# A change to a kernel

A Trainium2 kernel in Tile. Each change is traced through the code before it is run; then its result is given, and at the end why.

## The inputs

From the reference program:

~~~python
D_MODEL = 1024
BATCH = 1
SEQ = 512
DEPTH = 2
MEM_LEN = 256
MIX_WIDTH = D_MODEL
A_WIDTH = MIX_WIDTH // 2
HGRN_HEAD_DIM = 128
HGRN_HEADS = A_WIDTH // HGRN_HEAD_DIM
HGRN_CHUNK = 64
B_WIDTH = MIX_WIDTH - A_WIDTH
CONV_WIDTH = 31
C_WIDTH = MIX_WIDTH // 2
MOBA_HEAD_DIM = 64
MOBA_HEADS = C_WIDTH // MOBA_HEAD_DIM
MOBA_BLOCK = 256
MOBA_TOPK = 3
MOBA_QCHUNK = 64
D_WIDTH = MIX_WIDTH - C_WIDTH
SGU_CHUNK = 128
SGU_GROUPS = 4
SGU_GROUP_DIM = D_WIDTH // SGU_GROUPS
XA_HEADS = 4
XA_HEAD_DIM = D_MODEL // XA_HEADS
FFN_HIDDEN = ((-(-8 * D_MODEL // 3) + 255) // 256) * 256
EVEN_IN = 4 * A_WIDTH + 2 * B_WIDTH
ODD_IN = 3 * C_WIDTH + 2 * D_WIDTH
N_EVEN = (DEPTH + 1) // 2
N_ODD = DEPTH // 2
EPS = 1e-6
kernel_name = 'hybrid_hgrn2_conv_moba_sgu_trunk'
_first_inputs = setup_inputs
_narrow_inputs = setup_inputs
~~~

The reference program's inputs, by name, type and shape:

~~~text
x: float32 [1, 512, 1024]
mem: float32 [1, 256, 1024]
norm_mix: float32 [2, 1024]
norm_xattn: float32 [2, 1024]
norm_ffn: float32 [2, 1024]
mem_norm: float32 [1024]
final_norm: float32 [1024]
w_in_ab: float32 [1, 1024, 3072]
w_out_ab: float32 [1, 1024, 1024]
hgrn_lower_bounds: float32 [3, 512]
hgrn_out_norm: float32 [1, 512]
conv_dw_w: float32 [1, 31, 512]
conv_dw_b: float32 [1, 512]
conv_ln_g: float32 [1, 512]
conv_ln_b: float32 [1, 512]
w_in_cd: float32 [1, 1024, 2560]
w_out_cd: float32 [1, 1024, 1024]
sgu_ln_g: float32 [1, 512]
sgu_ln_b: float32 [1, 512]
sgu_w: float32 [1, 4, 128, 128]
sgu_b: float32 [1, 4, 128]
xa_wq: float32 [2, 1024, 1024]
xa_wkv: float32 [2, 1024, 2048]
xa_wo: float32 [2, 1024, 1024]
ffn_w_in: float32 [2, 1024, 5632]
ffn_w_out: float32 [2, 2816, 1024]
~~~

## The kernel

This version passes the check below. Parts that the changes do not touch are left out, as marked.

~~~python
from contextlib import ExitStack
import concourse.bass as bass
import concourse.tile as tile
from concourse import mybir
from concourse.masks import make_identity
from concourse._compat import with_exitstack
F32 = mybir.dt.float32
F32R = mybir.dt.float32r
I32 = mybir.dt.int32
AF = mybir.ActivationFunctionType
ALU = mybir.AluOpType
AX = mybir.AxisListType
P = 128
D = 1024
KT = D // P
T = 512
NT = T // P
MEM = 256
FH = 2816
HT = FH // P
EPS = 1e-6
NEG = -3.0e38
SLOTS = 68
class Trunk:
    def __init__(self, ctx, tc, a, out):
        self.tc, self.nc, self.a, self.out = tc, tc.nc, a, out
        self.n = 0
        self.streams = []
        pool = lambda name, bufs, **k: ctx.enter_context(tc.tile_pool(name=name, bufs=bufs, **k))
        self.const = pool("const", 1)
        self.resid = pool("resid", 1)
        self.big = pool("big", SLOTS)
        self.wraw = pool("wraw", 5)
        self.wsplit = pool("wsplit", 3)
        self.small = pool("small", 6)
        self.acc = pool("acc", 4, space=bass.MemoryType.PSUM)
        self.aux = pool("aux", 4, space=bass.MemoryType.PSUM)
    def uid(self, s):
        self.n += 1
        return f"{s}_{self.n}"
    def t(self, s, dt=F32):
        return self.big.tile([P, T], dt, tag="b", name=self.uid(s))
    def pair(self, s):
        return self.t(s + "h", F32R), self.t(s + "l", F32R)
    def pacc(self, s="acc"):
        return self.acc.tile([P, 512], F32, tag="acc", name=self.uid(s))
    def paux(self, s="aux"):
        return self.aux.tile([P, 512], F32, tag="aux", name=self.uid(s))
    def sm(self, s, n, dt=F32):
        return self.small.tile([P, n], dt, tag=f"s{n}", name=self.uid(s))
    def weave(self, stream):
        self.streams.append([stream, 0])
    def tick(self):
        for s in list(self.streams):
            if s[1]:
                s[1] -= 1
                continue
            try:
                s[1] = next(s[0]) or 0
            except StopIteration:
                self.streams.remove(s)
    def drain(self):
        while self.streams:
            self.tick()
    def mm3(self, out, lhs, rhs, start, stop):
        seq = ((lhs[0], rhs[0]), (lhs[0], rhs[1]), (lhs[1], rhs[0]))
        for i, (w, x) in enumerate(seq):
            self.nc.tensor.matmul(out, lhsT=w, rhs=x, start=start and i == 0, stop=stop and i == 2,
                                  skip_group_check=True)
    def mm(self, out, lhs, rhs, start=True, stop=True):
        self.nc.tensor.matmul(out, lhsT=lhs, rhs=rhs, start=start, stop=stop, skip_group_check=True)
    def split(self, src, hi, lo):
        self.nc.scalar.activation(hi, src, AF.Copy)
        self.nc.vector.tensor_sub(lo, src, hi.bitcast(F32))
    def unit(self, w, k0, nk, c0, nc_):
        nc = self.nc
        raw = self.wraw.tile([P, nk, nc_], F32, tag="wr", name=self.uid("wr"))
        nc.sync.dma_start(raw, w[k0 * P:(k0 + nk) * P, c0:c0 + nc_].rearrange("(k p) c -> p k c", p=P))
        hi = self.wsplit.tile([P, nk, nc_], F32R, tag="wh", name=self.uid("wh"))
        lo = self.wsplit.tile([P, nk, nc_], F32R, tag="wl", name=self.uid("wl"))
        self.split(raw, hi, lo)
        return hi, lo
    def proj_t(self, w, c0, acts, n=T, k0=0, order=None, accs=None, stop=True):
        begin = accs is None
        if begin:
            accs = [self.pacc("pt") for _ in range(2)]
        ks = order or list(range(len(acts)))
        groups = []
        for k in ks:
            if groups and len(groups[-1]) < 4 and groups[-1][-1] == k - 1:
                groups[-1].append(k)
            else:
                groups.append([k])
        for gi, g in enumerate(groups):
            hi, lo = self.unit(w, k0 + g[0], len(g), c0, 256)
            for m in range(2):
                for i, k in enumerate(g):
                    s = slice(m * P, (m + 1) * P)
                    self.mm3(accs[m][:, :n], (hi[:, i, s], lo[:, i, s]), acts[k],
                             start=begin and gi == 0 and i == 0,
                             stop=stop and gi == len(groups) - 1 and i == len(g) - 1)
                self.tick()
        return accs
    def proj_tok(self, w, c0, acts, nt=NT):
        accs = [self.pacc("pk") for _ in range(nt)]
        for u in range(len(acts) // 2):
# ... lines 107 to 116 left out
    def constants(self):
        nc, a, c = self.nc, self.a, self.const
        self.ident = c.tile([P, P], F32, name="ident")
        make_identity(nc, self.ident)
        rows = c.tile([P, P], F32, name="vec_rows")
        nc.vector.memset(rows, 0.0)
        self.col = {}
        at = 0
        for name, v in (("mix0", a["norm_mix"][0]), ("mix1", a["norm_mix"][1]),
                        ("xa0", a["norm_xattn"][0]), ("xa1", a["norm_xattn"][1]),
                        ("ffn0", a["norm_ffn"][0]), ("ffn1", a["norm_ffn"][1]),
                        ("mem", a["mem_norm"]), ("final", a["final_norm"]),
                        ("onorm", a["hgrn_out_norm"][0]), ("cb", a["conv_dw_b"][0]),
                        ("cg", a["conv_ln_g"][0]), ("cbeta", a["conv_ln_b"][0])):
            n = v.shape[0] // P
            nc.scalar.dma_start(rows[at:at + n], v.rearrange("(k p) -> k p", p=P))
            self.col[name] = at
            at += n
        vecs = c.tile([P, P], F32, name="vecs")
        ps = self.paux("vec")
        nc.tensor.transpose(ps[:, :P], rows, self.ident)
        nc.vector.tensor_copy(vecs, ps[:, :P])
        self.vecs = vecs
        crow = c.tile([P, P], F32, name="conv_rows")
        nc.vector.memset(crow, 0.0)
        nc.scalar.dma_start(crow[:124], a["conv_dw_w"][0].rearrange("k (i p) -> (k i) p", p=P))
        self.cw = c.tile([P, P], F32, name="cw")
        ps = self.paux("cvec")
        nc.tensor.transpose(ps[:, :P], crow, self.ident)
        nc.vector.tensor_copy(self.cw, ps[:, :P])
        def ones(name, v, n):
            o = c.tile([P, n], F32, name=name)
            nc.vector.memset(o, v)
            return o
        self.o1024 = ones("o1024", 1.0 / 1024, 1)
        self.o512 = ones("o512", 1.0 / 512, P)
        self.o128 = ones("o128", 1.0 / 128, 1)
        self.mhalf = ones("mhalf", -0.5, 4)
    def vcol(self, name, k):
        i = self.col[name] + k
        return self.vecs[:, i:i + 1]
    def hgrn_constants(self):
        nc, c, a = self.nc, self.const, self.a
        self.tri = c.tile([P, 4, P], F32, name="tri")
        nc.gpsimd.memset(self.tri, 1.0)
        nc.gpsimd.affine_select(out=self.tri, in_=self.tri, compare_op=ALU.is_ge, fill=0.0, base=0,
                                pattern=[[0, 4], [1, P]], channel_multiplier=-1)
        nc.gpsimd.memset(self.tri[0:64, :, 64:128], 0.0)
        self.rev = c.tile([P, P], F32, name="rev")
        nc.gpsimd.memset(self.rev, 1.0)
        nc.gpsimd.affine_select(out=self.rev, in_=self.rev, compare_op=ALU.is_ge, fill=0.0, base=-1,
                                pattern=[[-1, P]], channel_multiplier=1)
        nc.gpsimd.memset(self.rev[64:128, 0:64], 0.0)
        hb = [self.t("hb") for _ in range(3)]
        for i in range(3):
            nc.scalar.dma_start(hb[i], a["hgrn_lower_bounds"][i].partition_broadcast(P))
        m = self.t("hm")
        nc.vector.tensor_max(m, hb[0], hb[1])
        nc.vector.tensor_max(m, m, hb[2])
        for i in range(3):
            nc.vector.tensor_sub(hb[i], hb[i], m)
            nc.scalar.activation(hb[i], hb[i], AF.Exp)
        nc.vector.tensor_add(m, hb[0], hb[1])
        nc.vector.tensor_add(m, m, hb[2])
        nc.vector.reciprocal(m, m)
        self.lb = hb[0]
        nc.vector.tensor_mul(self.lb, hb[0], m)
        self.oml = hb[1]
        nc.vector.tensor_scalar(self.oml, self.lb, -1.0, 1.0, op0=ALU.mult, op1=ALU.add)
    def tok_rstd(self, ms, n, s):
        e, r = self.sm(s + "e", 4), self.sm(s + "r", 4)
        self.nc.vector.tensor_scalar(e[:, :n], ms, EPS, None, op0=ALU.add)
        self.nc.gpsimd.tensor_tensor(r[:, :n], e[:, :n], self.mhalf[:, :n], op=ALU.pow)
        return r
    def spread(self, r, n=NT):
        ps = self.paux("spread")
        for t in range(n):
            self.nc.tensor.transpose(ps[:, t * P:(t + 1) * P], r[:, t:t + 1].to_broadcast([P, P]), self.ident)
        return ps
    def colsum_tok(self, src, ones):
        ps = self.paux("cst")
        for t in range(NT):
            self.mm(ps[:, t:t + 1], src[:, t * P:(t + 1) * P], ones)
        return ps
    def x_part(self, k, src, g):
        nc = self.nc
        hi, lo = self.pair("xg")
        gc = self.vcol(g, k)
        nc.scalar.activation(hi, src, AF.Copy, scale=gc)
        nc.vector.scalar_tensor_tensor(lo, src, gc, hi.bitcast(F32), op0=ALU.mult, op1=ALU.subtract)
        self.square(k, src)
        self.xg[k] = (hi, lo)
    def square(self, k, src):
        nc = self.nc
        if k == 0 or self.ssum is None:
            self.ssum = self.t("ssum")
            nc.scalar.activation(self.ssum, src, AF.Square)
        else:
            sq = self.t("sq")
            nc.scalar.activation(sq, src, AF.Square)
            nc.gpsimd.tensor_add(self.ssum, self.ssum, sq)
    def new_x(self):
        self.xg = [None] * KT
        self.ssum = None
    def x_norm(self):
        ps = self.colsum_tok(self.ssum, self.o1024)
        self.r = self.tok_rstd(ps[:, :NT], NT, "xn")
        self.ssum = None
    def x_norm_bc(self):
        self.rb = self.t("rb")
        self.nc.vector.tensor_copy(self.rb, self.spread(self.r))
    def load_x(self):
        nc = self.nc
        x = self.a["x"][0]
        xin = []
        for t in range(NT):
            xt = self.wraw.tile([P, D], F32, tag="wr", name=self.uid("xin"))
            nc.sync.dma_start(xt, x[t * P:(t + 1) * P])
            xin.append(xt)
        self.x = []
        self.new_x()
        for k in range(KT):
            ps = self.paux("xt")
            for t in range(NT):
                nc.tensor.transpose(ps[:, t * P:(t + 1) * P], xin[t][:, k * P:(k + 1) * P], self.ident)
            xk = self.resid.tile([P, T], F32, name=f"x{k}", tag=f"x{k}")
            nc.vector.tensor_copy(xk, ps)
            self.x.append(xk)
            self.x_part(k, xk, "mix0")
    def out_proj(self, w, acts, g, order=None, k0=0, partial=False, late=None):
        nc = self.nc
        if not partial:
            self.new_x()
        ks = order or list(range(len(acts)))
        def done(mp, accs):
            for i in range(2):
                k = 2 * mp + i
                nc.vector.tensor_add(self.x[k], self.x[k], accs[i])
                if not partial:
                    if g is not None:
                        self.x_part(k, self.x[k], g)
                    else:
                        self.square(k, self.x[k])
                        self.final_part(k)
        mps = list(range(KT // 2))
        if late is not None:
            first = [self.proj_t(w, mp * 256, acts, order=ks[:late], k0=k0, stop=False) for mp in mps[:2]]
            self.drain()
            for mp in mps[:2]:
                done(mp, self.proj_t(w, mp * 256, acts, order=ks[late:], k0=k0, accs=first[mp]))
            mps = mps[2:]
        for mp in mps:
            done(mp, self.proj_t(w, mp * 256, acts, order=ks, k0=k0))
    def mem_kv(self, l):
        nc = self.nc
        mem, w = self.a["mem"][0], self.a["xa_wkv"][l]
        nm = MEM // P
        min_, ms = [], self.sm("mss", 4)
        for t in range(nm):
            mt = self.wraw.tile([P, D], F32, tag="wr", name=self.uid("min"))
            nc.sync.dma_start(mt, mem[t * P:(t + 1) * P])
            for h in range(2):
                junk = self.t("junk")
                nc.scalar.activation(junk, mt[:, h * 512:(h + 1) * 512], AF.Square,
                                     accum_out=ms[:, 2 * t + h:2 * t + h + 1])
            min_.append(mt)
        mt2 = self.sm("mt2", 2)
        for t in range(nm):
            nc.vector.tensor_add(mt2[:, t:t + 1], ms[:, 2 * t:2 * t + 1], ms[:, 2 * t + 1:2 * t + 2])
        nc.vector.tensor_scalar(mt2, mt2, 1.0 / D, None, op0=ALU.mult)
        rm = self.tok_rstd(mt2, nm, "mr")
        rmb = self.t("rmb")
        nc.vector.tensor_copy(rmb[:, :MEM], self.spread(rm, nm)[:, :MEM])
        acts = []
        for kp in range(KT // 2):
            ps = self.paux("mt")
            for i in range(2):
                for t in range(nm):
                    k = 2 * kp + i
                    nc.tensor.transpose(ps[:, i * MEM + t * P:i * MEM + (t + 1) * P],
                                        min_[t][:, k * P:(k + 1) * P], self.ident)
            hi, lo = self.pair("mg")
            for i in range(2):
                s = slice(i * MEM, (i + 1) * MEM)
                gc = self.vcol("mem", 2 * kp + i)
                nc.scalar.activation(hi[:, s], ps[:, s], AF.Copy, scale=gc)
                nc.vector.scalar_tensor_tensor(lo[:, s], ps[:, s], gc, hi[:, s].bitcast(F32),
                                               op0=ALU.mult, op1=ALU.subtract)
                acts.append((hi[:, s], lo[:, s]))
        kT = []
        for hp in range(KT // 2):
            accs = self.proj_t(w, hp * 256, acts, n=MEM)
            hi, lo = self.pair("kT")
            f = self.t("kf")
            for i in range(2):
                s = slice(i * MEM, (i + 1) * MEM)
                nc.vector.tensor_mul(f[:, s], accs[i][:, :MEM], rmb[:, :MEM])
                self.split(f[:, s], hi[:, s], lo[:, s])
                kT.append((hi[:, s], lo[:, s]))
        v = [[None] * 2 for _ in range(nm)]
        for half in range(2):
            accs = self.proj_tok(w, D + half * 512, acts, nt=nm)
            for t in range(nm):
                hi, lo = self.pair("vx")
                nc.scalar.activation(hi, accs[t], AF.Copy, scale=rm[:, t:t + 1])
                nc.vector.scalar_tensor_tensor(lo, accs[t], rm[:, t:t + 1], hi.bitcast(F32),
                                               op0=ALU.mult, op1=ALU.subtract)
                v[t][half] = (hi, lo)
        self.kv = kT, v
    def cross_head(self, h, q, rs, nrs, o):
        nc = self.nc
        kT, v = self.kv
        nm = MEM // P
        ps = []
# ... lines 331 to 375 left out
    def cross(self, l):
        nc = self.nc
        wq, wo = self.a["xa_wq"][l], self.a["xa_wo"][l]
        o = [None] * KT
        for h in range(4):
            accs = self.proj_t(wq, h * 256, self.xg)
            q = []
            for i in range(2):
                hi, lo = self.pair("q")
                self.split(accs[i], hi, lo)
                q.append((hi, lo))
            if h == 0:
                self.x_norm()
                rs, nrs = self.sm("rs", 4), self.sm("nrs", 4)
                nc.vector.tensor_scalar(rs, self.r, 1.0 / 16, None, op0=ALU.mult)
                nc.vector.tensor_scalar(nrs, self.r, -1.0 / 16, None, op0=ALU.mult)
            self.weave(self.cross_head(h, q, rs, nrs, o))
        self.out_proj(wo, o, f"ffn{l}", late=4)
    def ffn(self, l):
        nc = self.nc
        wi, wo = self.a["ffn_w_in"][l], self.a["ffn_w_out"][l]
        xg = self.xg
        j0 = 0
        for part, nj in enumerate((12, 10)):
            h = []
            for jp in range(nj // 2):
                c = (j0 + 2 * jp) * P
                aa = self.proj_t(wi, c, xg)
                if part == 0 and jp == 0:
                    self.x_norm()
                    self.x_norm_bc()
                s = [self.t("fa") for _ in range(2)]
                for i in range(2):
                    nc.vector.tensor_mul(s[i], aa[i], self.rb)
                    nc.scalar.activation(s[i], s[i], AF.Silu)
                gg = self.proj_t(wi, FH + c, xg)
# ... lines 412 to 422 left out
    def conv(self, i, c, out):
        nc = self.nc
        o = self.t("cv")
        wk = lambda k: self.cw[:, 4 * k + i:4 * k + i + 1]
        nc.vector.tensor_scalar(o, c, wk(30), self.vcol("cb", i), op0=ALU.mult, op1=ALU.add)
        for s in range(1, 31):
            nc.vector.scalar_tensor_tensor(o[:, s:], c[:, :T - s], wk(30 - s), o[:, s:],
                                           op0=ALU.mult, op1=ALU.add)
            if s % 2 == 0:
                yield 0
        out[i] = o
    def convs(self, c, out):
        for i in range(4):
            while c[i] is None:
                yield 0
            yield from self.conv(i, c[i], out)
    def conv_norm(self, cv):
        nc = self.nc
        cs = self.t("cs")
        nc.gpsimd.tensor_add(cs, cv[0], cv[1])
        for i in (2, 3):
            nc.gpsimd.tensor_add(cs, cs, cv[i])
        mu = self.paux("mu")
        self.mm(mu, self.o512, cs)
        for i in range(4):
            nc.vector.tensor_sub(cv[i], cv[i], mu)
            sq = cs if i == 0 else self.t("csq")
            nc.scalar.activation(sq, cv[i], AF.Square)
            if i:
                nc.gpsimd.tensor_add(cs, cs, sq)
        ps = self.colsum_tok(cs, self.o512[:, :1])
        r = self.tok_rstd(ps[:, :NT], NT, "cn")
        rb = self.spread(r)
        out = []
        for i in range(4):
            nc.vector.tensor_mul(cv[i], cv[i], rb)
            nc.scalar.activation(cv[i], cv[i], AF.Silu, scale=self.vcol("cg", i), bias=self.vcol("cbeta", i))
            hi, lo = self.pair("ob")
            self.split(cv[i], hi, lo)
            out.append((hi, lo))
        return out
    def hgrn_head(self, h, q, sg, lnf, kf, kd, v, out):
        nc = self.nc
        hs = slice(h * P, (h + 1) * P)
        ps = self.paux("cum")
        for t in range(NT):
            self.mm(ps[:, t * P:(t + 1) * P], lnf[t][:, hs], self.tri[:, 0])
        ep, en = self.t("ep"), self.t("en")
        nc.scalar.activation(en, ps, AF.Exp, scale=-1.0)
        nc.scalar.activation(ep, ps, AF.Exp)
        ps = self.paux("kfT")
        for t in range(NT):
            nc.tensor.transpose(ps[:, t * P:(t + 1) * P], kf[t][:, hs], self.ident)
        nc.vector.tensor_mul(en, ps, en)
        nc.vector.tensor_mul(q, q, ep)
        yield 0
        st = [self.t("st") for _ in range(2)]
        prev = None
        for n in range(7):
            if n % 4 == 0:
                if n:
                    yield 0
                ps = self.paux("kv")
            half = slice(64 * (n % 2), 64 * (n % 2) + 64)
            kvs = ps[:, (n % 4) * P:(n % 4 + 1) * P]
            self.mm(kvs, kd[n // 2][half, hs], v[n // 2][half, hs])
            new = st[n // 4][:, (n % 4) * P:(n % 4 + 1) * P]
            if prev is None:
                nc.vector.tensor_copy(new, kvs)
            else:
                nc.vector.scalar_tensor_tensor(new, prev, ep[:, n * 64 + 63:n * 64 + 64], kvs,
                                               op0=ALU.mult, op1=ALU.add)
            prev = new
        yield 1
        ps = self.paux("att")
        for t in range(NT):
            s = slice(t * P, (t + 1) * P)
            self.mm(ps[:, s], en[:, s], q[:, s])
        am = self.t("am")
        nc.gpsimd.memset(am, 0.0)
# ... lines 503 to 515 left out
        nc.vector.scalar_tensor_tensor(o, po, self.vcol("onorm", h), sg, op0=ALU.mult, op1=ALU.mult)
# ... lines 517 to 520 left out
        hi, lo = self.pair("oa")
        self.split(o, hi, lo)
        out[h] = (hi, lo)
    def mixer0(self):
        nc = self.nc
        w = self.a["w_in_ab"][0]
        xg = self.xg
        cv, cvo = [None] * 4, [None] * 4
        self.weave(self.convs(cv, cvo))
        for cp in range(2):
            bb = self.proj_t(w, 2560 + cp * 256, xg)
            if cp == 0:
                self.x_norm()
                self.x_norm_bc()
                self.hgrn_constants()
            s = [self.t("gb") for _ in range(2)]
            for i in range(2):
                nc.vector.tensor_mul(s[i], bb[i], self.rb)
                nc.scalar.activation(s[i], s[i], AF.Sigmoid)
            aa = self.proj_t(w, 2048 + cp * 256, xg)
            for i in range(2):
                c = self.t("c")
# ... lines 543 to 546 left out
        lnf, kf, kd, v = [], [], [], []
# ... lines 548 to 569 left out
        for hp in range(2):
# ... lines 571 to 578 left out
            for i in range(2):
                q = self.t("hq")
                nc.vector.tensor_mul(q, qq[i], self.rb)
                nc.scalar.activation(q, q, AF.Silu)
                h = 2 * hp + i
                self.weave(self.hgrn_head(h, q, sg[i], lnf, kf, kd, v, o))
        self.mem_kv(0)
        self.drain()
        o[4:] = self.conv_norm(cvo)
        self.out_proj(self.a["w_out_ab"][0], o, "xa0", order=[4, 5, 6, 7, 0, 1, 2, 3])
    def moba_head(self, h, q, k, vz, rs, nrs, ac):
        nc = self.nc
        hs = slice((h % 2) * 64, (h % 2) * 64 + 64)
        qh, ql = q[h // 2]
        kh, kl = k[h // 2]
        p = []
        for t in range(NT):
            n = (t + 1) * P
            w = max(n, 256)
            ts = slice(t * P, n)
            ps = self.paux("ms")
            self.mm3(ps[:, :w], (qh[hs, ts], ql[hs, ts]), (kh[hs, :w], kl[hs, :w]), True, True)
            nc.vector.tensor_add(ps[:, ts], ps[:, ts], self.causal)
            mx, nb, su, ri = (self.sm(s, 1) for s in ("mmx", "mnb", "msu", "mri"))
            nc.vector.reduce_max(mx, ps[:, :n], axis=AX.X)
            nc.vector.tensor_mul(nb, mx, nrs[:, t:t + 1])
            pt = self.t("mp")
            nc.scalar.activation(pt[:, :n], ps[:, :n], AF.Exp, bias=nb, scale=rs[:, t:t + 1], accum_out=su)
            nc.vector.reciprocal(ri, su)
            nc.gpsimd.tensor_scalar(pt[:, :n], pt[:, :n], ri, 1.0, op0=ALU.mult, op1=ALU.mult)
            p.append(pt)
            if t % 2:
                yield 0
        yield 1
        where = {0: (0, 0), 1: (1, 0), 3: (1, 384), 2: (2, 0)}
        pT = []
        for b, js in enumerate(((0,), (1, 3), (2,))):
            ps = self.paux("mt")
            n = 0
            for j in js:
                c = where[j][1]
                for t in range(j, NT):
                    nc.tensor.transpose(ps[:, c + (t - j) * P:c + (t - j + 1) * P],
                                        p[t][:, j * P:(j + 1) * P], self.ident)
                n = c + (NT - j) * P
            hi, lo = self.pair("mpT")
            self.split(ps[:, :n], hi[:, :n], lo[:, :n])
            pT.append((hi, lo))
            yield 0
        vs = slice((h % 4) * P, (h % 4 + 1) * P)
        for j in (0, 1, 2, 3):
            b, c = where[j]
            n = T - j * P
            vh, vl = vz[j]
            self.mm3(ac[:, j * P:], (vh[:, vs], vl[:, vs]), (pT[b][0][:, c:c + n], pT[b][1][:, c:c + n]),
                     start=h % 2 == 0 and j == 0, stop=h % 2 == 1 and j == 3)
        yield 0
    def moba(self, q, k, v, rs, nrs, o):
        for hp in range(4):
            while q[hp] is None:
                yield 0
            if hp % 2 == 0:
                vz = self.pad_v(v, hp // 2)
                yield 0
            ac = self.paux("mo")
            for h in (2 * hp, 2 * hp + 1):
                yield from self.moba_head(h, q, k, vz, rs, nrs, ac)
            hi, lo = self.pair("oc")
            self.split(ac, hi, lo)
            o[hp] = (hi, lo)
    def pad_v(self, v, half):
        nc = self.nc
        vz = []
        for t in range(NT):
            pr = self.pair("vz")
            for x in pr:
                nc.gpsimd.memset(x.bitcast(F32), 0.0)
            view = [bass.AP(tensor=x.tensor, offset=x.offset, ap=[x.ap[0], [256, 2], [192, 2], [1, 64]])
                    for x in pr]
            fs = v[t][:, half * 256:(half + 1) * 256].rearrange("p (a b c) -> p a b c", a=2, b=2)
            nc.scalar.activation(view[0], fs, AF.Copy)
            nc.vector.tensor_sub(view[1], fs, view[0].bitcast(F32))
            vz.append(pr)
        return vz
    def mixer1(self):
        nc, a, c = self.nc, self.a, self.const
        w = a["w_in_cd"][0]
        xg = self.xg
        self.causal = c.tile([P, P], F32, name="causal")
        nc.gpsimd.memset(self.causal, 0.0)
        nc.gpsimd.affine_select(out=self.causal, in_=self.causal, compare_op=ALU.is_ge, fill=NEG, base=0,
                                pattern=[[-1, P]], channel_multiplier=1)
        lng, lnb, sbb, ws = self.t("lng"), self.t("lnb"), self.t("sbb"), self.t("ws")
# ... lines 672 to 674 left out
        nc.gpsimd.dma_start(ws.rearrange("p (g s) -> p g s", g=4), a["sgu_w"][0].rearrange("g t s -> t g s"))
        nc.gpsimd.affine_select(out=ws.rearrange("p (g s) -> p g s", g=4), in_=ws.rearrange("p (g s) -> p g s", g=4),
                                compare_op=ALU.is_ge, fill=0.0, base=0, pattern=[[0, 4], [-1, P]],
                                channel_multiplier=1)
        ps = self.paux("wst")
        for g in range(4):
            nc.tensor.transpose(ps[:, g * P:(g + 1) * P], ws[:, g * P:(g + 1) * P], self.ident)
        wsT = self.t("wsT")
        nc.vector.tensor_copy(wsT, ps)
        q, k = [None] * 4, [None] * 4
        o = [None] * KT
        def keys(pp):
            kk = self.proj_t(w, 512 + pp * 256, xg)
            if pp == 0:
                self.x_norm()
                self.x_norm_bc()
            for i in range(2):
                f = self.t("mk")
                nc.vector.tensor_mul(f, kk[i], self.rb)
                hi, lo = self.pair("mkk")
                self.split(f, hi, lo)
                k[2 * pp + i] = (hi, lo)
        def queries(pp):
            qq = self.proj_t(w, pp * 256, xg)
            for i in range(2):
                hi, lo = self.pair("mq")
                self.split(qq[i], hi, lo)
                q[2 * pp + i] = (hi, lo)
        keys(0)
        rs, nrs = self.sm("mrs", 4), self.sm("mnrs", 4)
        nc.vector.tensor_scalar(rs, self.r, 0.125, None, op0=ALU.mult)
        nc.vector.tensor_scalar(nrs, self.r, -0.125, None, op0=ALU.mult)
        vv = self.proj_tok(w, 1024, xg)
        v = []
# ... lines 709 to 722 left out
        for t in range(NT):
# ... lines 724 to 731 left out
            for g in range(4):
                nc.vector.tensor_scalar(z[:, g * P:(g + 1) * P], z[:, g * P:(g + 1) * P], mv[:, 2 * g:2 * g + 1],
                                        rz[:, g:g + 1], op0=ALU.subtract, op1=ALU.mult)
            nc.vector.tensor_mul(z, z, lng)
            nc.vector.tensor_add(z, z, lnb)
        def gate(g, u):
            ps = self.paux("mix")
            for t in range(NT):
                self.mm(ps[:, t * P:(t + 1) * P], zn[t][:, g * P:(g + 1) * P], wsT[:, g * P:(g + 1) * P])
            m = self.t("m")
            nc.vector.tensor_add(m.rearrange("p (a b) -> p a b", a=4), ps.rearrange("p (a b) -> p a b", a=4),
                                 sbb[:, None, g * P:(g + 1) * P].to_broadcast([P, 4, P]))
            nc.vector.tensor_mul(m, m, u)
            hi, lo = self.pair("od")
            self.split(m, hi, lo)
            o[4 + g] = (hi, lo)
# ... lines 748 to 756 left out
    def final_part(self, k):
        nc = self.nc
        if k == 0:
            self.y = [[self.t("y") for _ in range(2)] for _ in range(NT)]
        f = self.t("fx")
        nc.vector.tensor_scalar(f, self.x[k], self.vcol("final", k), None, op0=ALU.mult)
        ps = self.paux("yt")
        for t in range(NT):
            nc.tensor.transpose(ps[:, t * P:(t + 1) * P], f[:, t * P:(t + 1) * P], self.ident)
        for t in range(NT):
            eng = nc.scalar.copy if t % 2 else nc.vector.tensor_copy
            eng(self.y[t][k // 4][:, (k % 4) * P:(k % 4 + 1) * P], ps[:, t * P:(t + 1) * P])
    def finish(self):
        nc = self.nc
        self.x_norm()
        for t in range(NT):
            for h in range(2):
                y = self.y[t][h]
                if (t + h) % 2:
                    nc.scalar.activation(y, y, AF.Copy, scale=self.r[:, t:t + 1])
                else:
                    nc.vector.tensor_scalar(y, y, self.r[:, t:t + 1], None, op0=ALU.mult)
                nc.sync.dma_start(self.out[0][t * P:(t + 1) * P, h * 512:(h + 1) * 512], y)
    def run(self):
        with self.tc.manual_schedule(engines={self.nc.tensor.engine}):
            self.trunk()
    def trunk(self):
        self.constants()
        self.load_x()
        self.mixer0()
        self.cross(0)
        self.ffn(0)
        self.mixer1()
        self.cross(1)
        self.ffn(1)
        self.finish()
@with_exitstack
def trunk_kernel(ctx: ExitStack, tc: tile.TileContext, a, out):
    Trunk(ctx, tc, a, out).run()
_INS = ['x', 'mem', 'norm_mix', 'norm_xattn', 'norm_ffn', 'mem_norm', 'final_norm', 'w_in_ab', 'w_out_ab',
        'hgrn_lower_bounds', 'hgrn_out_norm', 'conv_dw_w', 'conv_dw_b', 'conv_ln_g', 'conv_ln_b', 'w_in_cd',
        'w_out_cd', 'sgu_ln_g', 'sgu_ln_b', 'sgu_w', 'sgu_b', 'xa_wq', 'xa_wkv', 'xa_wo', 'ffn_w_in', 'ffn_w_out']
def kernel(**inputs):
# ... lines 800 to 806 left out
    for name in _INS:
        a = _np.ascontiguousarray(inputs[name])
        arrays[f"in_{name}_dram"] = a
        args[name] = nc.dram_tensor(f"in_{name}_dram", a.shape, _mybir.dt.from_np(a.dtype), kind="ExternalInput").ap()
    out = nc.dram_tensor("out_0_dram", (1, T, D), _mybir.dt.float32, kind="ExternalOutput").ap()
# ... lines 812 to 816 left out
~~~

## The check

Each version is built for the chip and then run in the instruction-level simulator with its race detector on. The run must end, and the outputs must be finite and agree with the reference within bounds. A version can fail by a data race, a semaphore race, a deadlock, NaN or inf, wrong values, a read of memory that it has not written, or a refusal by the build. The simulator fills memory that was never written with NaN and refuses most reads of bytes that still belong to an earlier tile. Tile gives a tile its slot at its first write; tiles of one tag take their slots in the order in which the code first writes them, while other ready work may be reordered; a deadlock over slots is found when the kernel is built.

## Change 1, to the kernel above

~~~diff
--- before.py
+++ after.py
@@ -20,12 +20,15 @@
 HT = FH // P
 EPS = 1e-6
 NEG = -3.0e38
-SLOTS = 68
+SLOTS = 66
+POOL_CONV = 2
+CONV_STEP = 2
 class Trunk:
     def __init__(self, ctx, tc, a, out):
         self.tc, self.nc, self.a, self.out = tc, tc.nc, a, out
         self.n = 0
         self.streams = []
+        self.col_tiles = []
         pool = lambda name, bufs, **k: ctx.enter_context(tc.tile_pool(name=name, bufs=bufs, **k))
         self.const = pool("const", 1)
         self.resid = pool("resid", 1)
@@ -61,6 +64,9 @@
                 self.streams.remove(s)
     def drain(self):
         while self.streams:
+            self.tick()
+    def until(self, done):
+        while not done():
             self.tick()
     def mm3(self, out, lhs, rhs, start, stop):
         seq = ((lhs[0], rhs[0]), (lhs[0], rhs[1]), (lhs[1], rhs[0]))
@@ -118,32 +124,8 @@
         nc, a, c = self.nc, self.a, self.const
         self.ident = c.tile([P, P], F32, name="ident")
         make_identity(nc, self.ident)
-        rows = c.tile([P, P], F32, name="vec_rows")
-        nc.vector.memset(rows, 0.0)
         self.col = {}
-        at = 0
-        for name, v in (("mix0", a["norm_mix"][0]), ("mix1", a["norm_mix"][1]),
-                        ("xa0", a["norm_xattn"][0]), ("xa1", a["norm_xattn"][1]),
-                        ("ffn0", a["norm_ffn"][0]), ("ffn1", a["norm_ffn"][1]),
-                        ("mem", a["mem_norm"]), ("final", a["final_norm"]),
-                        ("onorm", a["hgrn_out_norm"][0]), ("cb", a["conv_dw_b"][0]),
-                        ("cg", a["conv_ln_g"][0]), ("cbeta", a["conv_ln_b"][0])):
-            n = v.shape[0] // P
-            nc.scalar.dma_start(rows[at:at + n], v.rearrange("(k p) -> k p", p=P))
-            self.col[name] = at
-            at += n
-        vecs = c.tile([P, P], F32, name="vecs")
-        ps = self.paux("vec")
-        nc.tensor.transpose(ps[:, :P], rows, self.ident)
-        nc.vector.tensor_copy(vecs, ps[:, :P])
-        self.vecs = vecs
-        crow = c.tile([P, P], F32, name="conv_rows")
-        nc.vector.memset(crow, 0.0)
-        nc.scalar.dma_start(crow[:124], a["conv_dw_w"][0].rearrange("k (i p) -> (k i) p", p=P))
-        self.cw = c.tile([P, P], F32, name="cw")
-        ps = self.paux("cvec")
-        nc.tensor.transpose(ps[:, :P], crow, self.ident)
-        nc.vector.tensor_copy(self.cw, ps[:, :P])
+        self.vecs = [self.vectors("va", [(("mix0", "mix1"), a["norm_mix"])])]
         def ones(name, v, n):
             o = c.tile([P, n], F32, name=name)
             nc.vector.memset(o, v)
@@ -152,9 +134,42 @@
         self.o512 = ones("o512", 1.0 / 512, P)
         self.o128 = ones("o128", 1.0 / 128, 1)
         self.mhalf = ones("mhalf", -0.5, 4)
+    def vectors(self, name, vs):
+        nc, c = self.nc, self.const
+        rows = c.tile([P, P], F32, name=name + "r")
+        nc.vector.memset(rows, 0.0)
+        at = 0
+        for names, v in vs:
+            n = v.shape[0] * v.shape[1] // P
+            nc.scalar.dma_start(rows[at:at + n], v.rearrange("l (k p) -> (l k) p", p=P))
+            for i, x in enumerate(names):
+                self.col[x] = (len(self.col_tiles), at + i * (n // len(names)))
+            at += n
+        self.col_tiles.append(None)
+        return rows
+    def vectors_t(self, rows, name):
+        cols = self.const.tile([P, P], F32, name=name)
+        ps = self.paux(name)
+        self.nc.tensor.transpose(ps[:, :P], rows, self.ident)
+        self.nc.vector.tensor_copy(cols, ps[:, :P])
+        return cols
+    def more_constants(self):
+        a = self.a
+        rows = self.vectors("vb", [
+            (("xa0", "xa1"), a["norm_xattn"]), (("ffn0", "ffn1"), a["norm_ffn"]),
+            (("mem",), a["mem_norm"].rearrange("(o d) -> o d", o=1)),
+            (("final",), a["final_norm"].rearrange("(o d) -> o d", o=1)),
+            (("onorm",), a["hgrn_out_norm"]), (("cb",), a["conv_dw_b"]),
+            (("cg",), a["conv_ln_g"]), (("cbeta",), a["conv_ln_b"])])
+        crow = self.const.tile([P, P], F32, name="conv_rows")
+        self.nc.vector.memset(crow, 0.0)
+        self.nc.scalar.dma_start(crow[:124], a["conv_dw_w"][0].rearrange("k (i p) -> (k i) p", p=P))
+        yield 0
+        self.col_tiles[1] = self.vectors_t(rows, "vbc")
+        self.cw = self.vectors_t(crow, "cw")
     def vcol(self, name, k):
-        i = self.col[name] + k
-        return self.vecs[:, i:i + 1]
+        t, i = self.col[name]
+        return self.col_tiles[t][:, i + k:i + k + 1]
     def hgrn_constants(self):
         nc, c, a = self.nc, self.const, self.a
         self.tri = c.tile([P, 4, P], F32, name="tri")
@@ -218,31 +233,38 @@
     def new_x(self):
         self.xg = [None] * KT
         self.ssum = None
-    def x_norm(self):
+    def x_norm(self, spread=True):
+        self.r = self.rb = None
+        yield 1
         ps = self.colsum_tok(self.ssum, self.o1024)
         self.r = self.tok_rstd(ps[:, :NT], NT, "xn")
-        self.ssum = None
-    def x_norm_bc(self):
-        self.rb = self.t("rb")
-        self.nc.vector.tensor_copy(self.rb, self.spread(self.r))
+        if spread:
+            yield 1
+            ps = self.spread(self.r)
+            rb = self.t("rb")
+            self.nc.vector.tensor_copy(rb, ps)
+            self.rb = rb
     def load_x(self):
         nc = self.nc
         x = self.a["x"][0]
-        xin = []
-        for t in range(NT):
-            xt = self.wraw.tile([P, D], F32, tag="wr", name=self.uid("xin"))
-            nc.sync.dma_start(xt, x[t * P:(t + 1) * P])
-            xin.append(xt)
+        xin = [self.wraw.tile([P, D], F32, tag="wr", name=self.uid("xin")) for t in range(NT)]
+        for h in range(2):
+            for t in range(NT):
+                eng = nc.sync if t % 2 == 0 else nc.scalar
+                eng.dma_start(xin[t][:, h * 512:(h + 1) * 512], x[t * P:(t + 1) * P, h * 512:(h + 1) * 512])
+        self.constants()
+        self.col_tiles[0] = self.vectors_t(self.vecs[0], "vac")
         self.x = []
         self.new_x()
+        self.weave(self.more_constants())
         for k in range(KT):
             ps = self.paux("xt")
             for t in range(NT):
                 nc.tensor.transpose(ps[:, t * P:(t + 1) * P], xin[t][:, k * P:(k + 1) * P], self.ident)
             xk = self.resid.tile([P, T], F32, name=f"x{k}", tag=f"x{k}")
+            self.x_part(k, ps, "mix0")
             nc.vector.tensor_copy(xk, ps)
             self.x.append(xk)
-            self.x_part(k, xk, "mix0")
     def out_proj(self, w, acts, g, order=None, k0=0, partial=False, late=None):
         nc = self.nc
         if not partial:
@@ -257,7 +279,7 @@
                         self.x_part(k, self.x[k], g)
                     else:
                         self.square(k, self.x[k])
-                        self.final_part(k)
+                        self.weave(self.final_part(k))
         mps = list(range(KT // 2))
         if late is not None:
             first = [self.proj_t(w, mp * 256, acts, order=ks[:late], k0=k0, stop=False) for mp in mps[:2]]
@@ -267,10 +289,11 @@
             mps = mps[2:]
         for mp in mps:
             done(mp, self.proj_t(w, mp * 256, acts, order=ks, k0=k0))
-    def mem_kv(self, l):
-        nc = self.nc
-        mem, w = self.a["mem"][0], self.a["xa_wkv"][l]
+    def mem_prep(self):
+        nc = self.nc
+        mem = self.a["mem"][0]
         nm = MEM // P
+        self.mem = None
         min_, ms = [], self.sm("mss", 4)
         for t in range(nm):
             mt = self.wraw.tile([P, D], F32, tag="wr", name=self.uid("min"))
@@ -284,9 +307,9 @@
         for t in range(nm):
             nc.vector.tensor_add(mt2[:, t:t + 1], ms[:, 2 * t:2 * t + 1], ms[:, 2 * t + 1:2 * t + 2])
         nc.vector.tensor_scalar(mt2, mt2, 1.0 / D, None, op0=ALU.mult)
-        rm = self.tok_rstd(mt2, nm, "mr")
-        rmb = self.t("rmb")
-        nc.vector.tensor_copy(rmb[:, :MEM], self.spread(rm, nm)[:, :MEM])
+        rm = self.const.tile([P, nm], F32, name="rm")
+        nc.vector.tensor_copy(rm, self.tok_rstd(mt2, nm, "mr")[:, :nm])
+        yield 2
         acts = []
         for kp in range(KT // 2):
             ps = self.paux("mt")
@@ -303,6 +326,16 @@
                 nc.vector.scalar_tensor_tensor(lo[:, s], ps[:, s], gc, hi[:, s].bitcast(F32),
                                                op0=ALU.mult, op1=ALU.subtract)
                 acts.append((hi[:, s], lo[:, s]))
+            yield 0
+        rmb = self.const.tile([P, MEM], F32, name="rmb")
+        nc.vector.tensor_copy(rmb, self.spread(rm, nm)[:, :MEM])
+        self.mem = acts, rm, rmb
+    def mem_kv(self, l):
+        nc = self.nc
+        w = self.a["xa_wkv"][l]
+        nm = MEM // P
+        self.until(lambda: self.mem is not None)
+        acts, rm, rmb = self.mem
         kT = []
         for hp in range(KT // 2):
             accs = self.proj_t(w, hp * 256, acts, n=MEM)
@@ -310,7 +343,7 @@
             f = self.t("kf")
             for i in range(2):
                 s = slice(i * MEM, (i + 1) * MEM)
-                nc.vector.tensor_mul(f[:, s], accs[i][:, :MEM], rmb[:, :MEM])
+                nc.vector.tensor_mul(f[:, s], accs[i][:, :MEM], rmb)
                 self.split(f[:, s], hi[:, s], lo[:, s])
                 kT.append((hi[:, s], lo[:, s]))
         v = [[None] * 2 for _ in range(nm)]
@@ -377,6 +410,7 @@
         nc = self.nc
         wq, wo = self.a["xa_wq"][l], self.a["xa_wo"][l]
         o = [None] * KT
+        self.weave(self.x_norm(spread=False))
         for h in range(4):
             accs = self.proj_t(wq, h * 256, self.xg)
             q = []
@@ -385,7 +419,7 @@
                 self.split(accs[i], hi, lo)
                 q.append((hi, lo))
             if h == 0:
-                self.x_norm()
+                self.until(lambda: self.r is not None)
                 rs, nrs = self.sm("rs", 4), self.sm("nrs", 4)
                 nc.vector.tensor_scalar(rs, self.r, 1.0 / 16, None, op0=ALU.mult)
                 nc.vector.tensor_scalar(nrs, self.r, -1.0 / 16, None, op0=ALU.mult)
@@ -396,14 +430,13 @@
         wi, wo = self.a["ffn_w_in"][l], self.a["ffn_w_out"][l]
         xg = self.xg
         j0 = 0
+        self.weave(self.x_norm())
         for part, nj in enumerate((12, 10)):
             h = []
             for jp in range(nj // 2):
                 c = (j0 + 2 * jp) * P
                 aa = self.proj_t(wi, c, xg)
-                if part == 0 and jp == 0:
-                    self.x_norm()
-                    self.x_norm_bc()
+                self.until(lambda: self.rb is not None)
                 s = [self.t("fa") for _ in range(2)]
                 for i in range(2):
                     nc.vector.tensor_mul(s[i], aa[i], self.rb)
@@ -426,22 +459,30 @@
         wk = lambda k: self.cw[:, 4 * k + i:4 * k + i + 1]
         nc.vector.tensor_scalar(o, c, wk(30), self.vcol("cb", i), op0=ALU.mult, op1=ALU.add)
         for s in range(1, 31):
-            nc.vector.scalar_tensor_tensor(o[:, s:], c[:, :T - s], wk(30 - s), o[:, s:],
-                                           op0=ALU.mult, op1=ALU.add)
-            if s % 2 == 0:
+            if i < POOL_CONV:
+                m = self.t("cm")
+                nc.scalar.activation(m[:, s:], c[:, :T - s], AF.Copy, scale=wk(30 - s))
+                nc.gpsimd.tensor_add(o[:, s:], o[:, s:], m[:, s:])
+            else:
+                nc.vector.scalar_tensor_tensor(o[:, s:], c[:, :T - s], wk(30 - s), o[:, s:],
+                                               op0=ALU.mult, op1=ALU.add)
+            if s % CONV_STEP == 0:
                 yield 0
         out[i] = o
-    def convs(self, c, out):
-        for i in range(4):
+    def convs(self, c, out, which):
+        for i in which:
             while c[i] is None:
                 yield 0
             yield from self.conv(i, c[i], out)
-    def conv_norm(self, cv):
-        nc = self.nc
+    def conv_norm(self, cv, o):
+        nc = self.nc
+        while None in cv:
+            yield 0
         cs = self.t("cs")
-        nc.gpsimd.tensor_add(cs, cv[0], cv[1])
+        nc.vector.tensor_add(cs, cv[0], cv[1])
         for i in (2, 3):
-            nc.gpsimd.tensor_add(cs, cs, cv[i])
+            nc.vector.tensor_add(cs, cs, cv[i])
+        yield 0
         mu = self.paux("mu")
         self.mm(mu, self.o512, cs)
         for i in range(4):
@@ -450,17 +491,16 @@
             nc.scalar.activation(sq, cv[i], AF.Square)
             if i:
                 nc.gpsimd.tensor_add(cs, cs, sq)
-        ps = self.colsum_tok(cs, self.o512[:, :1])
-        r = self.tok_rstd(ps[:, :NT], NT, "cn")
+        yield 1
+        r = self.tok_rstd(self.colsum_tok(cs, self.o512[:, :1])[:, :NT], NT, "cn")
+        yield 0
         rb = self.spread(r)
-        out = []
         for i in range(4):
             nc.vector.tensor_mul(cv[i], cv[i], rb)
             nc.scalar.activation(cv[i], cv[i], AF.Silu, scale=self.vcol("cg", i), bias=self.vcol("cbeta", i))
             hi, lo = self.pair("ob")
             self.split(cv[i], hi, lo)
-            out.append((hi, lo))
-        return out
+            o[4 + i] = (hi, lo)
     def hgrn_head(self, h, q, sg, lnf, kf, kd, v, out):
         nc = self.nc
         hs = slice(h * P, (h + 1) * P)
@@ -478,22 +518,23 @@
         yield 0
         st = [self.t("st") for _ in range(2)]
         prev = None
-        for n in range(7):
-            if n % 4 == 0:
-                if n:
-                    yield 0
-                ps = self.paux("kv")
-            half = slice(64 * (n % 2), 64 * (n % 2) + 64)
-            kvs = ps[:, (n % 4) * P:(n % 4 + 1) * P]
-            self.mm(kvs, kd[n // 2][half, hs], v[n // 2][half, hs])
-            new = st[n // 4][:, (n % 4) * P:(n % 4 + 1) * P]
-            if prev is None:
-                nc.vector.tensor_copy(new, kvs)
-            else:
-                nc.vector.scalar_tensor_tensor(new, prev, ep[:, n * 64 + 63:n * 64 + 64], kvs,
-                                               op0=ALU.mult, op1=ALU.add)
-            prev = new
-        yield 1
+        for g in range(2):
+            ps = self.paux("kv")
+            ns = range(4 * g, min(4 * g + 4, 7))
+            for n in ns:
+                half = slice(64 * (n % 2), 64 * (n % 2) + 64)
+                self.mm(ps[:, (n % 4) * P:(n % 4 + 1) * P], kd[n // 2][half, hs], v[n // 2][half, hs])
+            for n in ns:
+                kvs = ps[:, (n % 4) * P:(n % 4 + 1) * P]
+                new = st[g][:, (n % 4) * P:(n % 4 + 1) * P]
+                if prev is None:
+                    nc.vector.tensor_copy(new, kvs)
+                else:
+                    nc.vector.scalar_tensor_tensor(new, prev, ep[:, n * 64 + 63:n * 64 + 64], kvs,
+                                                   op0=ALU.mult, op1=ALU.add)
+                prev = new
+            yield 0
+        yield 0
         ps = self.paux("att")
         for t in range(NT):
             s = slice(t * P, (t + 1) * P)
@@ -526,13 +567,15 @@
         w = self.a["w_in_ab"][0]
         xg = self.xg
         cv, cvo = [None] * 4, [None] * 4
-        self.weave(self.convs(cv, cvo))
+        self.weave(self.x_norm())
+        self.weave(self.convs(cv, cvo, (0, 1)))
+        self.weave(self.convs(cv, cvo, (2, 3)))
         for cp in range(2):
             bb = self.proj_t(w, 2560 + cp * 256, xg)
             if cp == 0:
-                self.x_norm()
-                self.x_norm_bc()
+                self.until(lambda: self.rb is not None)
                 self.hgrn_constants()
+                self.weave(self.mem_prep())
             s = [self.t("gb") for _ in range(2)]
             for i in range(2):
                 nc.vector.tensor_mul(s[i], bb[i], self.rb)
@@ -582,10 +625,10 @@
                 nc.scalar.activation(q, q, AF.Silu)
                 h = 2 * hp + i
                 self.weave(self.hgrn_head(h, q, sg[i], lnf, kf, kd, v, o))
+        self.weave(self.conv_norm(cvo, o))
         self.mem_kv(0)
-        self.drain()
-        o[4:] = self.conv_norm(cvo)
-        self.out_proj(self.a["w_out_ab"][0], o, "xa0", order=[4, 5, 6, 7, 0, 1, 2, 3])
+        self.until(lambda: None not in o[:4])
+        self.out_proj(self.a["w_out_ab"][0], o, "xa0", late=4)
     def moba_head(self, h, q, k, vz, rs, nrs, ac):
         nc = self.nc
         hs = slice((h % 2) * 64, (h % 2) * 64 + 64)
@@ -634,18 +677,33 @@
                      start=h % 2 == 0 and j == 0, stop=h % 2 == 1 and j == 3)
         yield 0
     def moba(self, q, k, v, rs, nrs, o):
-        for hp in range(4):
-            while q[hp] is None:
-                yield 0
-            if hp % 2 == 0:
-                vz = self.pad_v(v, hp // 2)
-                yield 0
-            ac = self.paux("mo")
-            for h in (2 * hp, 2 * hp + 1):
-                yield from self.moba_head(h, q, k, vz, rs, nrs, ac)
-            hi, lo = self.pair("oc")
-            self.split(ac, hi, lo)
-            o[hp] = (hi, lo)
+        left, active, ac, done = list(range(8)), [], {}, [0] * 4
+        vz = None
+        while left or active:
+            if left and len(active) < 2 and q[left[0] // 2] is not None:
+                h = left[0]
+                if h % 4 or not active:
+                    left.pop(0)
+                    if h % 4 == 0:
+                        vz = self.pad_v(v, h // 4)
+                    if h % 2 == 0:
+                        ac[h // 2] = self.paux("mo")
+                    active.append([h, self.moba_head(h, q, k, vz, rs, nrs, ac[h // 2]), 0])
+            for s in list(active):
+                if s[2]:
+                    s[2] -= 1
+                    continue
+                try:
+                    s[2] = next(s[1]) or 0
+                except StopIteration:
+                    active.remove(s)
+                    hp = s[0] // 2
+                    done[hp] += 1
+                    if done[hp] == 2:
+                        hi, lo = self.pair("oc")
+                        self.split(ac[hp], hi, lo)
+                        o[hp] = (hi, lo)
+            yield 0
     def pad_v(self, v, half):
         nc = self.nc
         vz = []
@@ -660,10 +718,8 @@
             nc.vector.tensor_sub(view[1], fs, view[0].bitcast(F32))
             vz.append(pr)
         return vz
-    def mixer1(self):
+    def sgu_constants(self):
         nc, a, c = self.nc, self.a, self.const
-        w = a["w_in_cd"][0]
-        xg = self.xg
         self.causal = c.tile([P, P], F32, name="causal")
         nc.gpsimd.memset(self.causal, 0.0)
         nc.gpsimd.affine_select(out=self.causal, in_=self.causal, compare_op=ALU.is_ge, fill=NEG, base=0,
@@ -676,18 +732,24 @@
         nc.gpsimd.affine_select(out=ws.rearrange("p (g s) -> p g s", g=4), in_=ws.rearrange("p (g s) -> p g s", g=4),
                                 compare_op=ALU.is_ge, fill=0.0, base=0, pattern=[[0, 4], [-1, P]],
                                 channel_multiplier=1)
+        self.sgu = lng, lnb, sbb, ws
+    def sgu_weights(self, ws):
+        nc = self.nc
         ps = self.paux("wst")
         for g in range(4):
             nc.tensor.transpose(ps[:, g * P:(g + 1) * P], ws[:, g * P:(g + 1) * P], self.ident)
         wsT = self.t("wsT")
         nc.vector.tensor_copy(wsT, ps)
+        return wsT
+    def mixer1(self):
+        nc, a = self.nc, self.a
+        w = a["w_in_cd"][0]
+        xg = self.xg
         q, k = [None] * 4, [None] * 4
         o = [None] * KT
         def keys(pp):
             kk = self.proj_t(w, 512 + pp * 256, xg)
-            if pp == 0:
-                self.x_norm()
-                self.x_norm_bc()
+            self.until(lambda: self.rb is not None)
             for i in range(2):
                 f = self.t("mk")
                 nc.vector.tensor_mul(f, kk[i], self.rb)
@@ -700,6 +762,9 @@
                 hi, lo = self.pair("mq")
                 self.split(qq[i], hi, lo)
                 q[2 * pp + i] = (hi, lo)
+        self.sgu_constants()
+        lng, lnb, sbb, ws = self.sgu
+        self.weave(self.x_norm())
         keys(0)
         rs, nrs = self.sm("mrs", 4), self.sm("mnrs", 4)
         nc.vector.tensor_scalar(rs, self.r, 0.125, None, op0=ALU.mult)
@@ -734,6 +799,7 @@
                                         rz[:, g:g + 1], op0=ALU.subtract, op1=ALU.mult)
             nc.vector.tensor_mul(z, z, lng)
             nc.vector.tensor_add(z, z, lnb)
+        wsT = self.sgu_weights(ws)
         def gate(g, u):
             ps = self.paux("mix")
             for t in range(NT):
@@ -760,6 +826,7 @@
             self.y = [[self.t("y") for _ in range(2)] for _ in range(NT)]
         f = self.t("fx")
         nc.vector.tensor_scalar(f, self.x[k], self.vcol("final", k), None, op0=ALU.mult)
+        yield 0
         ps = self.paux("yt")
         for t in range(NT):
             nc.tensor.transpose(ps[:, t * P:(t + 1) * P], f[:, t * P:(t + 1) * P], self.ident)
@@ -768,7 +835,8 @@
             eng(self.y[t][k // 4][:, (k % 4) * P:(k % 4 + 1) * P], ps[:, t * P:(t + 1) * P])
     def finish(self):
         nc = self.nc
-        self.x_norm()
+        self.weave(self.x_norm(spread=False))
+        self.drain()
         for t in range(NT):
             for h in range(2):
                 y = self.y[t][h]
@@ -781,7 +849,6 @@
         with self.tc.manual_schedule(engines={self.nc.tensor.engine}):
             self.trunk()
     def trunk(self):
-        self.constants()
         self.load_x()
         self.mixer0()
         self.cross(0)
~~~

### Trace

1. Hunks in order.
- `SLOTS` 68 to 66; `POOL_CONV`, `CONV_STEP`; `col_tiles`; `until`.
- Constants split into `vectors`, `vectors_t`, `more_constants`: const tiles, aux transposes, new `vcol`.
- `x_norm` becomes a generator: aux "cst", "spread", big "rb".
- `load_x`: half-row DMAs on two queues; `x_part` reads PSUM `ps`.
- `final_part` woven.
- `mem_prep` split from `mem_kv`: const `rm`, `rmb`, tag "wr".
- `cross`, `ffn`: woven `x_norm`.
- `conv`: ScalarE and GpSimd for i<2; two streams; `conv_norm` woven.
- `hgrn_head`: the kv matmuls of a group issued together into one aux tile.
- `mixer0`: `late=4`, order dropped.
- `moba`: two heads active, "mo" tiles in aux.
- `sgu_constants`, `sgu_weights`, `finish`, `trunk`.

2. Columns. "va" has n = 2·1024/128 = 16, so mix0 is (0,0) and mix1 is (0,8). "vb" runs after one append, so t=1. The offsets are xa 0/8, ffn 16/24, mem 32, final 40, onorm 48, cb 52, cg 56, cbeta 60, ending at row 64 of 128. `col_tiles[0]` is set before the first `x_part`.

3. Is `col_tiles[1]` traced before use? The first `proj_t` has groups [0-3] and [4-7] with two ticks each, so four ticks. Tick 1 runs `more_constants` to its yield, and `x_norm` sets skip 1. Tick 2 writes `vbc` and `cw`. Tick 3 runs colsum, and tick 5, inside `until`, writes `rb`. `conv` needs `c[0]`, which comes after a second `proj_t`, so `cw` exists by then.

4. `load_x`. Four "wr" tiles fit in five slots. Each tile is first written at h=0 in order t=0..3. `x_part` reads PSUM on ScalarE and VectorE. `scalar_tensor_tensor(lo, src, gc, hi...)` has one PSUM tensor input, which is legal. Two different engines on one bank are serialised by Tile's bank tracker. The GpSimd add in `square` touches only SBUF.

5. `ssum`. In `ffn`, part 0's partial `out_proj` calls neither `new_x` nor `square`. `x_norm` reads `self.ssum` at tick 3, before any later `new_x`. Since `k == 0` reallocates, dropping `self.ssum = None` changes nothing. `self.r = self.rb = None` runs on tick 1, inside the `proj_t` that precedes each `until`, so a stale `rb` is not picked up.

6. `mem_prep`. `rm` and `rmb` are const tiles written by `tensor_copy` before `self.mem` is set. Two `min_` tiles hold "wr" slots until their transposes are traced a few ticks later. Three slots remain for `unit`, whose raw tiles are released by `split` on ScalarE and VectorE. The call for layer 1 lies in left-out lines of mixer1. The eight `acts` tiles may now live longer out of 66 slots, and the total cannot be formed from the printed lines.

7. `conv` for i<2. `activation(m[:, s:], c[:, :T - s], AF.Copy, scale=wk(30 - s))` writes columns s..511. `tensor_add(o[:, s:], o[:, s:], m[:, s:])` reads the same columns, for s=1 (511 columns) through s=30 (482). All operands are in SBUF and the sum equals the fused form. `conv_norm` waits on `None in cv` and fills `o[4:]`. In `out_proj(late=4)`, `ks[:4]` reads o[0..3] after `until`, and `drain()` precedes `ks[4:]`.

8. `hgrn_head`, the kv loop. For g=0 the matmuls are:
- n=0: operands at partitions 0-63, output columns 0-127.
- n=1: partitions 64-127, columns 128-255.
- n=2: partitions 0-63, columns 256-383.
- n=3: partitions 64-127, columns 384-511.

For g=1, n=4,5,6 follow the same alternation. `ps = self.paux("kv")` is [128,512] fp32, 2 KiB per partition, exactly one bank. Each output spans all 128 partitions because `hs` has 128 columns. The Trainium skill, "TensorE: Matmul & The Clock Gate", says the row position of a matmul follows its operands' start partition and that matmuls in distinct row groups run concurrently. So n=0 and n=1 are different row tiles.

9. What separates them? In the old loop, `tensor_copy(new, kvs)` on VectorE read the bank between n=0 and n=1. Tile serialises same-bank accesses of two engines, so matmul n+1 waited for that read, and the read waited for matmul n. That was a semaphore chain through VectorE on every trip. The new code puts `for n in ns: self.mm(...)` first, with no instruction of another engine on this bank in between. `manual_schedule` covers TensorE, and the four matmuls stand adjacent in its stream. Between two TensorE instructions Tile gives queue order only, which does not suffice across row tiles. The Trainium skill, "PSUM — Partial Sum Buffer", states that different row tiles cannot access one bank at the same time and that software must synchronise them. It records a collision error at four or more fp32 columns, and these matmuls write 128. In-order start does not keep n=1 from overlapping n=0. The written-bits are harmless, since each matmul has `start=True` and disjoint columns. The finding is an unordered pair of TensorE writes to one bank and quadrant, first in head 0 of mixer0, independent of data.

10. `moba` accumulation. Head h starts in round 1 and head h+1 in round 2. Both have the same yields, and the even head runs first in `active`. So the even head's j=0 `start` matmul covers `ac[:, 0:]`, all 512 columns, before the odd head accumulates. `ac[1]` is created only after head 0 has left. At most two "mo" tiles are open, leaving two aux slots for "ms", "mt" and "mix", each read in the segment that writes it. "s1" has 6 slots and each `mx, nb, su, ri` set is consumed within its t, so no cycle forms there. Score matmuls of heads at `hs` 0 and 64 use separate aux tiles, hence separate banks while both are live. `pad_v` for h=4 waits for `not active`. Two heads hold about 20 big tiles at once, with 66 slots, so a slot deadlock is possible but cannot be counted. The lines that weave `moba` are left out.

11. `final_part`. k=0 is woven first and creates `self.y` on its first tick. In `finish`, `drain` runs k=6,7 to the end (ticks 1 and 2) and `x_norm` on tick 3. `self.r` is therefore set before the scaling.

12. Weighing. A slot deadlock from 66 slots with longer-lived tiles would be met at the build, ahead of any run, but the printed lines show it only as possible. The kv matmuls of step 9 lose their only ordering on every schedule: alternating row tiles write one PSUM bank back to back. The forecast is a PSUM bank conflict reported as a data race in `hgrn_head`, with deadlock second.

Verdict before the run: it fails with a data race (chance of passing: 17 in 100).

### Result

The version failed with a data race.

~~~text
PsumBankConflict: PSUM bank conflict (core 0): PE WRITE(kv_263_1379) and the earlier PE WRITE(kv_263_1379) both use PSUM bank 4, partitions 0-31, and nothing orders them: the earlier instruction is PE instruction #586 and engine PE is only synchronized with PE instructions through #561. PSUM collision: two Tensor Engine matmuls from different row tiles (stationary operands at SBUF partitions 0 and 64, tiling mode 64x128) write the same PSUM bank quadrant (partitions 0-127 and 0-127) without ordering. The PE array runs different row tiles of one tiling mode concurrently; on trn2 this is NRT error 1004 (PSUM_COLLISION) at 4 or more fp32 columns per matmul and silently wrong sums at 1-2 columns.
Prior Instruction I-1380 :  PE Matmult wait:S[Activation_49]>=140 out=[dt.float32@kv_263_1379_set:[[512, 128], [1, 128]]] in=[dt.float32@v_204_1093_set:[[512, 64], [1, 128]], dt.float32@kd_209_1103_set:[[512, 64], [1, 128]]] start_tensor_calc=True stop_tensor_calc=True tile_size=(64, 128) tile_position=(0, 0) 
Current Instruction I-1381 :  PE Matmult out=[dt.float32@kv_263_1379_set+128:[[512, 128], [1, 128]]] in=[dt.float32@v_204_1093_set+32768:[[512, 64], [1, 128]], dt.float32@kd_209_1103_set+32768:[[512, 64], [1, 128]]] start_tensor_calc=True stop_tensor_calc=True tile_size=(64, 128) tile_position=(64, 0) 
~~~

## Trying a fix

Step 9 found this: I-1380 and I-1381 are its n=0 and n=1, tile positions (0, 0) and (64, 0), both in `kv_263_1379`, bank 4. A repair can separate row tiles by bank; separate `kv` tiles keep the grouped matmuls. No other printed line mixes row tiles.

~~~diff
--- before.py
+++ after.py
@@ -520,11 +520,11 @@
         prev = None
         for g in range(2):
-            ps = self.paux("kv")
+            ps = [self.paux("kv") for _ in range(2)]
             ns = range(4 * g, min(4 * g + 4, 7))
             for n in ns:
                 half = slice(64 * (n % 2), 64 * (n % 2) + 64)
-                self.mm(ps[:, (n % 4) * P:(n % 4 + 1) * P], kd[n // 2][half, hs], v[n // 2][half, hs])
+                self.mm(ps[n % 2][:, (n % 4) * P:(n % 4 + 1) * P], kd[n // 2][half, hs], v[n // 2][half, hs])
             for n in ns:
-                kvs = ps[:, (n % 4) * P:(n % 4 + 1) * P]
+                kvs = ps[n % 2][:, (n % 4) * P:(n % 4 + 1) * P]
                 new = st[g][:, (n % 4) * P:(n % 4 + 1) * P]
                 if prev is None:
~~~

Even n now write one bank and odd n another, so each bank sees one row tile per group and queue order suffices. Each group takes two of the four aux slots, and its VectorE reads are traced before the next yield, so no printed stream holds them across a yield. The build already accepted 66 big slots. The remaining risk is a later fault that the stopped run hid. Chance of passing: 84 in 100.

The patched version passed the check.

The run confirms that the build accepts two `kv` tiles a group and that the race is gone; the patched version was not run on a chip. The patch cures the fault: a bank now sees one row tile per group. It keeps the grouped matmuls and gives up one more of four `aux` slots while a group runs. The three changed lines were run together. The try's "No other printed line mixes row tiles" holds only within one PSUM tile: the score matmuls of `moba_head` also use row tiles at 0 and 64, in separate `aux` tiles. No printed line shows another place to mend.

## Why change 1 failed

The Trainium skill, "PSUM — Partial Sum Buffer", gives the rule: different row tiles must not access one bank at the same time, and software has to synchronise them. Before the change a VectorE read of `kvs` stood between each pair of these matmuls in one bank, and Tile ordered the next matmul behind it. The fault is real on a chip: these matmuls are far wider than the four fp32 columns from which that page records the collision error.

The trace in hindsight. Step 9 decided it, on the partitions and columns of step 8. Its "on every trip" is too wide: n=4 took a new `kv` tile, so no shared bank ordered its matmul behind the read of n=3. The message does not name the head, but I-1380 reads `kd` and `v` at offset 0, where `hs` starts only for h=0, so "head 0" holds. Step 6 speaks, under `mem_prep`, of a call for layer 1 in left-out lines; that can only be `mem_kv(1)`, because the diff weaves `mem_prep` once, in `mixer0`, and the left-out lines are unchanged. Steps 6 and 10 left the slot count open because it depends on left-out lines, among them the weaving of `moba`. The failing run already settled that doubt: the version was built and ran as far as the race, so 66 slots caused no deadlock at the build. The patched version keeps those lines, and its run shows no second fault in the simulator.

To carry over. When matmuls are regrouped so that another engine's read no longer stands between them, list each matmul's operand start partition and PSUM bank. Matmuls from different row tiles of one tiling mode, here at 0 and 64, that write the same quadrant of one bank with no other engine's access to it between them need a cure such as separate live PSUM tiles or an explicit order.
